# A change to a kernel

A Trainium2 kernel in raw Bass. Each change is traced through the code before it is run; then its result is given, and at the end why.

## The inputs

From the reference program:

~~~python
D_MODEL = 1024
BATCH = 1
SEQ = 2048
DEPTH = 1
N_MIXERS = 2
N_SSM_LAYERS = (DEPTH + N_MIXERS - 1) // N_MIXERS
N_ATTN_LAYERS = DEPTH // N_MIXERS
SSM_EXPAND = 2
SSM_D_INNER = SSM_EXPAND * D_MODEL
SSM_HEAD_DIM = 64
SSM_HEADS = SSM_D_INNER // SSM_HEAD_DIM
SSM_STATE = 128
SSM_GROUPS = 8
SSM_HEADS_PER_GROUP = SSM_HEADS // SSM_GROUPS
SSM_CONV = 4
SSM_CHUNK = 256
SSM_CONV_DIM = SSM_D_INNER + 2 * SSM_GROUPS * SSM_STATE
SSM_IN_DIM = SSM_D_INNER + SSM_CONV_DIM + SSM_HEADS
ATTN_HEADS = 16
ATTN_HEAD_DIM = D_MODEL // ATTN_HEADS
MOBA_BLOCK = 256
MOBA_TOPK = 3
Q_BLOCK = 128
N_EXPERTS = 32
N_EXPERT_GROUPS = 4
EXPERTS_PER_GROUP = N_EXPERTS // N_EXPERT_GROUPS
TOP_K = 2
D_EXPERT = 512
DEEPNORM_ALPHA = (2.0 * DEPTH) ** 0.25
DEEPNORM_BETA = (8.0 * DEPTH) ** -0.25
LN_EPS = 1e-5
RMS_EPS = 1e-5
NEG_INF = -1e30
kernel_name = "hybrid_ssd_moba_grouped_moe_deepnorm"
~~~

The reference program's inputs, by name, type and shape:

~~~text
x: float32 [1, 2048, 1024]
c: float32 [1, 1024]
w_ada: float32 [1, 1024, 6144]
b_ada: float32 [1, 6144]
ln_g: float32 [1, 2, 1024]
ln_b: float32 [1, 2, 1024]
ssm_w_in: float32 [1, 1024, 6176]
ssm_conv_w: float32 [1, 4, 4096]
ssm_conv_b: float32 [1, 4096]
ssm_dt_bias: float32 [1, 32]
ssm_a_log: float32 [1, 32]
ssm_d: float32 [1, 32]
ssm_norm_w: float32 [1, 2048]
ssm_w_out: float32 [1, 2048, 1024]
attn_w_qkv: float32 [0, 1024, 3072]
attn_w_o: float32 [0, 1024, 1024]
w_router: float32 [1024, 32]
b_router: float32 [32]
moe_w_gate: float32 [1, 32, 1024, 512]
moe_w_up: float32 [1, 32, 1024, 512]
moe_w_down: float32 [1, 32, 512, 1024]
~~~

## The kernel

This version passes the check below. Parts that the changes do not touch are left out, as marked.

~~~python
from contextlib import ExitStack
import concourse.bass as bass
from concourse import mybir
F32 = mybir.dt.float32
F32R = mybir.dt.float32r
I32 = mybir.dt.int32
ALU = mybir.AluOpType
ACT = mybir.ActivationFunctionType
AX = mybir.AxisListType
P = 128
D = 1024
SEQ = 2048
KK = D // P
TT = SEQ // P
# ... lines 15 to 23 left out
SUBS = SPAN // P
# ... lines 25 to 29 left out
TAPS = 4
# ... lines 31 to 37 left out
EPS = 1e-5
# ... lines 39 to 42 left out
def in_loop(i, low=0, high=1 << 30):
    return not isinstance(i, int) or low <= i < high
def constants(nc, k, ctx):
    block = ctx.enter_context(nc.Block())
    @block.gpsimd
    def _(pool):
# ... lines 49 to 53 left out
        nc.gpsimd.memset(k.negh[:], -0.5).then_inc(k.const_set, 1)
        nc.gpsimd.iota(k.tidx_i[:], pattern=[[1, P]], base=0, channel_multiplier=0).then_inc(k.const_set, 1)
        nc.gpsimd.iota(k.tok_i[:], pattern=[[P, TT]], base=0, channel_multiplier=1).then_inc(k.const_set, 1)
        nc.gpsimd.memset(k.eps[:], EPS).then_inc(k.const_set, 1)
# ... lines 58 to 80 left out
def mixer_steps(nc, k):
    with ExitStack() as ctx:
        sb, ps, sem = k.makers(ctx)
# ... lines 84 to 97 left out
        with ExitStack() as early:
            first, _, _ = k.makers(early)
            wring = [first(f"w_ada_ring{n}", [P, D]) for n in range(KK)]
        hm.append(sb("hm1", [P, 2, KK, SPAN], F32R))
        zero = sb("zero_rows", [P, GW])
        with ExitStack() as early:
# ... lines 104 to 106 left out
            with ExitStack() as earlier:
                c_tanh = k.makers(earlier)[0]("c_tanh", [P, D])
# ... lines 109 to 127 left out
        with ExitStack() as early:
            first, _, _ = k.makers(early)
            nv, e, u = (first(n, [P, GROUPS, SUBS * RH]) for n in "nv e u".split())
            row_end = first("row_end", [P, 2, GROUPS, SUBS * RH])
            dtb, al = first("dtb", [P, HEADS]), first("al", [P, HEADS])
        wada, csr = sb("w_ada_part", [P, D]), sb("cs_row", [P, D])
# ... lines 134 to 139 left out
        small_in, bias_in, bias_one, slice_done, slice_added, wdt_hi_s, wdt_lo_s = (sem(n) for n in (
            "small_in bias_in bias_one slice_done slice_added wdt_hi_s wdt_lo_s").split())
        slice_in = [sem(f"slice_in{n}") for n in range(KK)]
        x_in = [sem(f"x_in{n}") for n in range(XR)]
        full, hm_hi, hm_lo, piece_dt, al_done, dts_done, dt_tr, par_done, v_done, chain, act_chain, ac_mm, end_mm = (
            sem(n) for n in ("full hm_hi hm_lo piece_dt al_done dts_done dt_tr par_done v_done chain act_chain ac_mm "
                             "end_mm").split())
        row_ready, row_out = sem("row_ready"), sem("row_out")
        piece_out = [sem(f"piece_out{n}") for n in range(HR)]
        saved = [sem(f"saved{n}") for n in range(2)]
# ... lines 150 to 156 left out
        def heads_of(row):
            return row[:].rearrange("p (g r) -> p g r", g=GROUPS).unsqueeze(2).to_broadcast([P, GROUPS, SUBS, RH])
        def pieces_at(j):
            return () if j < 4 else (2 * j - 8, 2 * j - 7) if j < 8 else (j,)
        w_in = [sem(f"w_in{r}") for r in range(RAW)]
        hm_in = [sem(f"hm_in{b}") for b in range(2)]
        y_stored = [sem(f"y_stored{h}") for h in range(2)]
        c_in, c_th, csr_done, ada_in, ada_done = (sem(n) for n in "c_in c_th csr_done ada_in ada_done".split())
        (w_hi_s, w_lo_s, ac_in, zero_set, zero_out, proj, pj_read, halo, tap, th_done, silu, zmm, zth_done, zs_done,
         xs_tr, b_tr, g_mm, ymm, stmm, yn_tr, xs_out, bs_out, yt_out, diff, seg, ex, gm_done, wt, stm_done, st_done,
         t1_done, y_done, yn_done, sq_done, xdt_done, xend_done, xd_done, y3, gt, ms_done, rs_done) = (
             sem(n) for n in (
                 "w_hi_s w_lo_s ac_in zero_set zero_out proj pj_read halo tap th_done silu zmm zth_done zs_done "
                 "xs_tr b_tr g_mm ymm stmm yn_tr xs_out bs_out yt_out diff seg ex gm_done wt stm_done st_done "
                 "t1_done y_done yn_done sq_done xdt_done xend_done xd_done y3 gt ms_done rs_done").split())
# ... lines 172 to 177 left out
        def cols(j, a=0, n=SUBS):
# ... lines 179 to 182 left out
        def _(sp):
# ... lines 184 to 197 left out
            def rows(i):
# ... lines 199 to 205 left out
                sp.dma_start(dec[:].rearrange("p n t -> p (n t)"),
                             k.acd.rearrange("(i n) t -> i (n t)", i=STEPS)[(i % SPANS) * GROUPS + i // SPANS]
                             .partition_broadcast(P)).then_inc(ac_in, 16)
# ... lines 209 to 213 left out
            def ada_load(n):
# ... lines 215 to 220 left out
                sp.dma_start(wada[:], k.d["w_ada_t"][2 * D + n * P:2 * D + (n + 1) * P, :]).then_inc(ada_in, 16)
            def clear(g):
                n = MAXT // 2 // GROUPS
                sp.dma_start(k.ysd[(MAXT // 2 + n * g) * P:(MAXT // 2 + n * g + n) * P, :]
                             .rearrange("(p t) (q n) -> p (t q) n", p=P, n=GW),
                             zero[:].unsqueeze(1).to_broadcast([P, n * D // GW, GW])).then_inc(zero_out, 16)
# ... lines 227 to 242 left out
            sp.dma_start(csr[:], k.d["c_row"][0].partition_broadcast(P)).then_inc(c_in, 16)
# ... lines 244 to 299 left out
        def _(pool):
            def products(j, h):
                part = cols(j, 2 * h, 2)
# ... lines 303 to 327 left out
            def root(j, h):
                part = slice(2 * h, 2 * h + 2)
                pool.wait_ge(sq_done, 4 * j + 2 * h + 2)
                nc.gpsimd.tensor_tensor(ms[:, part], ss[:, part], k.eps[:], ALU.add).then_inc(ms_done, 1)
                pool.wait_ge(ms_done, 2 * j + h + 1)
                nc.gpsimd.tensor_tensor(rs[:, part], ms[:, part], k.negh[:], ALU.pow).then_inc(rs_done, 1)
# ... lines 334 to 531 left out
        def _(act):
# ... lines 533 to 545 left out
            def out_proj(i, m):
# ... lines 547 to 553 left out
                nc.scalar.activation(cv[m % 2][:], pj[m % 2][:], ACT.Identity, bias=par[:, TAPS:TAPS + 1],
                                     scale=par[:, TAPS - 1:TAPS]).then_inc(pj_read, 1)
# ... lines 556 to 581 left out
            def squares(j, h):
                act.wait_ge(gt, 2 * j + h + 1)
                if j:
                    act.wait_ge(ms_done, 2 * j + h - 1)
                for a in range(2 * h, 2 * h + 2):
                    nc.scalar.activation(t1[h][:, a % 2], xw[:, a], ACT.Square, scale=0.5 * GW ** -0.5,
                                         accum_out=ss[:, a:a + 1]).then_inc(sq_done, 1)
            def gates(i, h):
# ... lines 590 to 592 left out
                nc.scalar.activation(zs[i % 2][:, 2 * h:2 * h + 2].rearrange("p a n -> p (a n)"), pz[:], ACT.Tanh,
                                     scale=0.5).then_inc(zth_done, 1)
            def hm_high(b, first, last):
                for p in range(KK * b + first, KK * b + last):
                    kk = p % KK
                    if b != 1:
                        act.wait_ge(x_in[p % XR], 16 * (p // XR + 1))
                        act.wait_ge(slice_added, KK if b else kk + 1)
                        nc.scalar.activation(xq[p % XR][:], xq[p % XR][:], ACT.Identity, bias=mcol[:, kk:kk + 1],
                                             scale=mcol[:, KK + kk:KK + kk + 1]).then_inc(full, 1)
# ... lines 603 to 629 left out
            act.dma_start(dtb[:], k.d["dt_bias"].partition_broadcast(P)).then_inc(small_in, 16)
            act.dma_start(al[:], k.d["a_log"].partition_broadcast(P)).then_inc(small_in, 16)
            act.dma_start(k.drow[:], k.d["d_skip"].partition_broadcast(P)).then_inc(small_in, 16)
            act.wait_ge(c_in, 16)
            nc.scalar.activation(c_tanh[:], csr[:], ACT.Tanh, scale=0.5).then_inc(c_th, 1)
# ... lines 635 to 669 left out
            for i in range(1, STEPS + 1):
# ... lines 671 to 700 left out
                if j >= 0:
                    squares(j, 0)
                if here:
                    gates(i, 0)
                if j >= 0:
                    squares(j, 1)
# ... lines 707 to 717 left out
        def _(dve):
# ... lines 719 to 743 left out
            def gate_by_sigmoid(i, m):
                dve.wait_ge(th_done, CONV * i + m + 1)
                dst = (bx, cx[i % 2], x0, x1)[m]
                nc.vector.scalar_tensor_tensor(out=dst[:], in0=dst[:], scalar=1.0, in1=cv[m % 2][:], op0=ALU.add,
# ... lines 748 to 753 left out
            def segments(i):
                dve.wait_ge(ac_in, 16 * (i + 1))
                nc.vector.tensor_tensor(dec[:], dec[:], k.tab[:, 1, cols(i)].unsqueeze(2)
# ... lines 757 to 786 left out
            def combine(j, h):
                dve.wait_ge(ymm, SUBS * j + 2 * h + 2)
                if j:
                    dve.wait_ge(sq_done, 4 * j + 2 * h - 2)
                nc.vector.tensor_tensor(heads(t1[h], 0), yx[:].rearrange("p (n q) -> p n q", q=HD),
                                        k.tab[:, 2, cols(j, 2 * h, 2)].unsqueeze(2).to_broadcast([P, 2 * RH, HD]),
# ... lines 793 to 796 left out
            def normed(j, h):
                dve.wait_ge(rs_done, 2 * j + h + 1)
                for a in range(2 * h, 2 * h + 2):
                    nc.vector.tensor_scalar(xw[:, a], xw[:, a], rs[:, a:a + 1], None, ALU.mult).then_inc(yn_done, 1)
            def ada(n):
                dve.wait_ge(ada_in, 16 * (n + 1))
                nc.vector.tensor_tensor_reduce(out=wada[:], in0=wada[:], in1=csr[:], scale=1.0, scalar=0.0,
                                               op0=ALU.mult, op1=ALU.add, accum_out=k.ada[:, n:n + 1]
# ... lines 805 to 810 left out
            def ada_slice(n):
# ... lines 812 to 814 left out
                nc.vector.tensor_tensor_reduce(out=w[:], in0=w[:], in1=csr[:], scale=1.0, scalar=0.0, op0=ALU.mult,
                                               op1=ALU.add, accum_out=mcol[:, col:col + 1]).then_inc(slice_done, 1)
# ... lines 817 to 934 left out
            for i in range(1, STEPS + 1):
# ... lines 936 to 984 left out
                if j >= 0:
                    state(SUBS * j + 3)
                    combine(j, 1)
                    normed(j, 0)
# ... lines 989 to 995 left out
                if j >= 0:
                    normed(j, 1)
# ... lines 998 to 1000 left out
def out_projection(nc, k, lgP, first):
    with ExitStack() as ctx:
        sb, ps, sem = k.makers(ctx)
        HALF = YTILES // 2
        AHEAD = 6
        w_hi, w_lo = sb("wo_hi", [P, YTILES, D], F32R), sb("wo_lo", [P, YTILES, D], F32R)
        yraw = sb("yraw", [P, HALF, P])
        with ExitStack() as early:
            wraw = [k.makers(early)[0](f"wo_raw{b}", [P, D]) for b in range(4)]
        (yhi1, ylo1), (yhi0, ylo0) = ([sb(f"{n}{b}", [P, YTILES, P], F32R) for n in ("yhi", "ylo")] for b in (1, 0))
        yhi, ylo = (yhi0, yhi1), (ylo0, ylo1)
        r, h2, h2t = sb("r", [P, D]), sb("h2", [P, D]), sb("h2t", [P, KK, P])
        wr = sb("w_router", [P, KK, EXPERTS])
        bst, mv, ve, nmr = sb("bst", [P, 2, 6]), sb("mv", [P, 2]), sb("ve", [P, 1]), sb("nmr", [P, 1])
        rstd = sb("rstd", [P, 1])
# ... lines 1016 to 1018 left out
        m1, m2 = (sb(n, [P, EARLY * EGROUPS]) for n in "m1 m2".split())
# ... lines 1020 to 1022 left out
        position, total = first
# ... lines 1024 to 1027 left out
        wo_in = [sem(f"wo_in{b}") for b in range(AHEAD)]
        (bias_in, wo_hi_done, wo_lo_done, cols_ready, rows_tr, rows_out, rows_set, row_in, mix) = (sem(n) for n in (
            "bias_in wo_hi_done wo_lo_done cols_ready rows_tr rows_out rows_set row_in mix").split())
        eq = flat[:, 0:NE]
        gs, gh, i1 = (flat[:, (2 * E + n * EGROUPS) * EARLY:(2 * E + (n + 1) * EGROUPS) * EARLY] for n in range(3))
        rb_in, p_ready, exp_done, eq_ready, pos_mm, chain = (sem(n) for n in (
            "rb_in p_ready exp_q eq_ready pos_mm chain_q").split())
        (y_in, wr_in, hi_done, lo_done, o_mm, t_done, r_done, bn_done, mv_done, ve_done, rstd_done, nmr_done,
         xn_done, xa_out, ha_done, h2_done, h2_out, tr_done, ht_done, lg_mm, xm_done, xa_done) = (sem(n) for n in (
             "y_in wr_in yhi_done ylo_done o_mm t_done r_done bn_done mv_done ve_done rstd_done nmr_done "
             "xn_done xa_out ha_done h2_done h2_out trh_done ht_done lg_mm xm_done xa_done").split())
        x_in = sem("xo_in")
        block = ctx.enter_context(nc.Block())
        def loop(eng, step, extra=0):
            step(0, 0)
            step(1, 1)
            with eng.Fori(1, TT // 2 - 1) as h:
                step(2 * h, 0)
                step(2 * h + 1, 1)
            for i in range(TT - 2, TT + extra):
                step(i, i % 2)
# ... lines 1049 to 1053 left out
        def _(sp):
# ... lines 1055 to 1058 left out
            def load_y(i, half):
                if half or in_loop(i, 1):
                    sp.wait_ge(lo_done, 2 * i + half)
                sp.dma_start(yraw[:], k.ytd[bass.ds(i, 1)].rearrange("a p m t -> (a p) m t")
                             [:, half * HALF:(half + 1) * HALF, :]).then_inc(y_in, 16)
            def step(i, b):
                if in_loop(i, 0, TT - 1):
                    load_y(i + 1, 0)
                if not in_loop(i, 1):
                    sp.wait_ge(wo_lo_done, YTILES)
                if in_loop(i, 1):
                    sp.wait_ge(xa_out, 16 * i)
                sp.dma_start(r[:], k.d["x"].rearrange("(a p) n -> a p n", p=P)[bass.ds(i, 1)]
                             .rearrange("a p n -> (a p) n")).then_inc(x_in, 16)
                if in_loop(i, 0, TT - 1):
                    load_y(i + 1, 1)
# ... lines 1075 to 1080 left out
            for row, src in ((k.a1, "ln_g"), (k.b1, "ln_b")):
                sp.dma_start(row[:], k.d[src][0].partition_broadcast(P)).then_inc(row_in, 16)
            sp.wait_ge(rows_out, 16)
            for row, n in ((k.g1, 0), (k.b2, 1), (k.a2, 2)):
                sp.dma_start(row[:], k.adad[n].partition_broadcast(P)).then_inc(row_in, 16)
            sp.dma_start(wr[:], k.d["w_router"].rearrange("(kk p) e -> p kk e", p=P)).then_inc(wr_in, 16)
            sp.dma_start(rb[:], k.d["b_router"].partition_broadcast(P)).then_inc(rb_in, 16)
            loop(sp, step)
        @block.gpsimd
        def _(pool):
            def step(i, b):
                pool.wait_ge(ve_done, i + 1)
                nc.gpsimd.tensor_tensor(rstd[:], ve[:], k.negh[:, 0:1], ALU.pow).then_inc(rstd_done, 1)
                pool.wait_ge(xn_done, i + 1)
                pool.wait_ge(ha_done, i + 1)
                nc.gpsimd.tensor_tensor(r[:], r[:], k.a1[:], ALU.mult).then_inc(xm_done, 1)
                pool.wait_ge(xm_done, i + 1)
                nc.gpsimd.tensor_tensor(r[:], r[:], k.b1[:], ALU.add).then_inc(xa_done, 1)
            loop(pool, step)
        @block.tensor
        def _(pe):
# ... lines 1102 to 1128 left out
            def logits(j):
# ... lines 1130 to 1134 left out
                for kk in range(KK):
                    mm = nc.tensor.matmul(lgP[:, bass.ds(j * EXPERTS, EXPERTS)], h2t[:, kk, :], wr[:, kk, :],
                                          start=kk == 0, stop=kk == KK - 1)
                mm.then_inc(lg_mm, 1)
            def step(i, b):
                here, before = in_loop(i, 0, TT), in_loop(i, 1, TT + 1)
                if not in_loop(i, 1):
                    first_products()
                    return
                if here:
                    pe.wait_ge(lo_done, 2 * (i + 1))
                    if in_loop(i, 2):
                        pe.wait_ge(t_done, 2 * (i - 1))
                    products(b, 0)
                if isinstance(i, int) and i == TT:
                    rank(0, EARLY)
                if before:
                    turn(i - 1)
                if here:
                    products(b, 1)
                if before:
                    logits(i - 1)
            def rank(t0, t1):
# ... lines 1158 to 1164 left out
                for t in range(t0, t1):
# ... lines 1166 to 1170 left out
                    mm = nc.tensor.matmul(total[:, 0:E], k.ones[:], part, start=t == 0, stop=t == TT - 1,
# ... lines 1172 to 1175 left out
            loop(pe, step, 1)
            rank(EARLY, TT)
        @block.scalar
        def _(act):
# ... lines 1180 to 1184 left out
            def split(i, b):
                if not in_loop(i, 2):
                    act.wait_ge(wo_lo_done, YTILES)
                for half in range(2):
                    split_half(i, b, half)
            def high_w(m):
                act.wait_ge(wo_in[m % AHEAD], 16 * (m // AHEAD + 1))
                nc.scalar.activation(w_hi[:, m, :], wraw[m % AHEAD], ACT.Copy, scale=k.nwcol[:, m:m + 1]
                                     ).then_inc(wo_hi_done, 1)
            def step(i, b):
                j = i - 1
                if in_loop(j, 0, TT):
                    act.wait_ge(nmr_done, j + 1)
                    nc.scalar.activation(r[:], r[:], ACT.Identity, bias=nmr[:], scale=rstd[:]).then_inc(xn_done, 1)
                    act.wait_ge(h2_done, j + 1)
                    if in_loop(j, 1, TT):
                        act.wait_ge(h2_out, 16 * j)
                    act.dma_start(k.h2d[bass.ds(j * P, P), :], h2[:]).then_inc(h2_out, 16)
                    if in_loop(j, 1, TT):
                        act.wait_ge(lg_mm, j)
                    for n in range(2):
                        act.wait_ge(tr_done, 2 * j + n + 1)
                        nc.scalar.copy(h2t[:, 4 * n:4 * n + 4, :].rearrange("p q t -> p (q t)"), tp[n][:]
                                       ).then_inc(ht_done, 1)
                    if isinstance(j, int) and j == TT - 1:
                        power(1, TT - EARLY)
                    act.wait_ge(xa_done, j + 1)
                    act.dma_start(k.xad[bass.ds(j, 1)].rearrange("a p n -> (a p) n"), r[:]).then_inc(xa_out, 16)
                if in_loop(i, 0, TT - 1):
                    split(i + 1, 1 - b)
                if isinstance(i, int) and i == TT - 2:
                    power(0, EARLY)
# ... lines 1217 to 1231 left out
            loop(act, step, 1)
# ... lines 1233 to 1235 left out
        def _(dve):
# ... lines 1237 to 1249 left out
            def mix_rows():
                dve.wait_ge(row_in, 16 * 5)
# ... lines 1252 to 1259 left out
            def tile(j, jb):
# ... lines 1261 to 1269 left out
                nc.vector.scalar_tensor_tensor(out=r[:], in0=r[:], scalar=ALPHA, in1=h2[:], op0=ALU.mult,
                                               op1=ALU.add).then_inc(r_done, 1)
                dve.wait_ge(r_done, j + 1)
                for n in range(2):
                    nc.vector.bn_stats(bst[:, n, :], r[:, n * 512:(n + 1) * 512]).then_inc(bn_done, 1)
                dve.wait_ge(bn_done, 2 * (j + 1))
                dve.sem_inc(k.passed, 1)
                nc.vector.bn_aggr(mv[:], bst[:].rearrange("p a b -> p (a b)")).then_inc(mv_done, 1)
                dve.wait_ge(mv_done, j + 1)
                nc.vector.tensor_scalar(ve[:], mv[:, 1:2], EPS, None, ALU.add).then_inc(ve_done, 1)
                dve.wait_ge(rstd_done, j + 1)
                nc.vector.scalar_tensor_tensor(out=nmr[:], in0=mv[:, 0:1], scalar=-1.0, in1=rstd[:], op0=ALU.mult,
                                               op1=ALU.mult).then_inc(nmr_done, 1)
# ... lines 1283 to 1286 left out
            def step(i, b):
                if in_loop(i, 1):
                    tile(i - 1, 1 - b)
                if in_loop(i, 0, TT - 1):
                    low(i + 1, 1 - b)
                if not in_loop(i, 1):
                    mix_rows()
                if isinstance(i, int) and i == TT - 2:
                    choose(0, 0, EARLY)
# ... lines 1296 to 1307 left out
            def first_max(values, m, n, w, idx, hot):
# ... lines 1309 to 1313 left out
                link(v.tensor_reduce(idx, c, AX.X, ALU.min))
                link(v.tensor_scalar(idx, idx, float(EPG), None, ALU.add))
                link(v.tensor_tensor(hot, along(k.tidx[:, 0:w], n, w), over(idx, n, w), ALU.is_equal))
            def choose(r, t0, n):
# ... lines 1318 to 1324 left out
                ga, gb = k.gate_a[:, t0:t0 + n], k.gate_b[:, t0:t0 + n]
# ... lines 1326 to 1345 left out
                for a, g in ((a1, ga), (a2, gb)):
                    link(v.tensor_tensor(a, a, hot, ALU.mult))
                    link(v.tensor_reduce(g, rows(a, EGROUPS), AX.X, ALU.add))
                link(v.tensor_tensor(s, ga, gb, ALU.add))
                link(v.reciprocal(s, s))
                for g in (ga, gb):
                    link(v.tensor_tensor(g, g, s, ALU.mult))
            dve.wait_ge(bias_in, 16)
            for cols, one in ((slice(0, KK), 1.0), (slice(KK, 2 * KK), 0.0), (slice(2 * KK, 4 * KK), 1.0)):
                nc.vector.scalar_tensor_tensor(out=k.ada[:, cols], in0=k.ada[:, cols], scalar=one,
                                               in1=adab[:, cols], op0=ALU.add, op1=ALU.add
# ... lines 1357 to 1363 left out
            loop(dve, step, 1)
            choose(1, EARLY, TT - EARLY)
            dve.wait_ge(pos_mm, 2)
def experts(nc, k, first):
    with ExitStack() as ctx:
        sb, ps, sem = k.makers(ctx)
# ... lines 1370 to 1375 left out
        ix = [sb(f"ix{b}", [P, 1], I32) for b in range(2)]
        xg = [sb(f"xg{b}", [P, D]) for b in range(2)]
# ... lines 1378 to 1380 left out
        ye = [sb(f"ye{b}", [P, D]) for b in range(2)]
        g2 = sb("g2", [P, D])
        E = EXPERTS
        nt_i, lp_i = sb("nt_i", [P, E], I32), sb("lp_i", [1, 1], I32)
        nt, end, base, cmp = (sb(n, [P, E]) for n in "nt end base cmp".split())
        slf, pf, tf = (sb(n, [P, 2 * TT]) for n in "slf pf tf".split())
        sl_i, p_i, t_i = (sb(n, [P, 2 * TT], I32) for n in "sl_i p_i t_i".split())
        tok1, before = sb("tok1", [P, TT]), sb("before", [P, 1])
# ... lines 1389 to 1393 left out
        position, total = first
        gp, up, hp = ps("gp_e", [P, 512]), ps("up_e", [P, 512]), ps("hp_e", [P, 512])
        yp = [ps(f"yp{n}", [P, 512]) for n in range(2)]
        ids_ready, ids_mm, lanes_done, marks_done, te_done, te_mm, table_ready, g2_in, chain = (sem(n) for n in (
            "ids_ready ids_mm lanes_done marks_done te_done te_mm table_ready g2_in chain_d").split())
        loaded = [sem(f"w_loaded{q}") for q in range(PIECES)]
        hi_done = [sem(f"w_hi_done{q}") for q in range(PIECES)]
        lo_done = [sem(f"w_lo_done{q}") for q in range(PIECES)]
        used = [sem(f"w_used{q}") for q in range(PIECES)]
        x_in = [sem(f"xg_in{b}") for b in range(2)]
        ye_out = [sem(f"ye_out{b}") for b in range(2)]
        (ix_ready, x_tr, xt_hi_done, xt_lo_done, th_done, a_done, h_done, h_tr, ht_hi_done, ht_lo_done, ye_done) = (
            sem(n) for n in ("ix_ready x_tr xt_hi_done xt_lo_done the_done a_done h_done h_tr ht_hi_done ht_lo_done "
                             "ye_done").split())
        block = ctx.enter_context(nc.Block())
        def loop(eng, step):
            eng.wait_ge(table_ready, 1)
            last = eng.value_load(k.last_pair[0:1, 0:1], min_val=TT - 1, max_val=MAXT // 2 - 1)
            step(0, 0)
            step(1, 1)
            with eng.Fori(1, last + 1) as q:
                step(2 * q, 0)
                step(2 * q + 1, 1)
            return last
        @block.sync
        def _(sp):
            def load(t, pieces):
                if in_loop(t, 1):
                    e = sp.value_load(k.tile_expert[0:1, bass.ds(t, 1)], min_val=0, max_val=EXPERTS - 1)
                    fresh = sp.value_load(k.fresh[0:1, bass.ds(t, 1)], min_val=0, max_val=1)
                else:
                    e = 0
                for q in pieces:
                    if q < GU:
                        w = k.d["w_gate" if q < 2 else "w_up"][bass.ds(e, 1)]
                        w = w.rearrange("e (kk p) f -> p (e kk) f", p=P)[:, (q % 2) * 4:(q % 2) * 4 + 4, :]
                    else:
                        w = k.d["w_down"][bass.ds(e, 1)]
                        w = w.rearrange("e (kk p) f -> p (e kk) f", p=P)[:, :, (q - GU) * 512:(q - GU + 1) * 512]
                    if in_loop(t, 1):
                        sp.wait_ge(lo_done[q], t)
                        sp.dma_start(raw[q][:], w, cond=fresh > 0).then_inc(loaded[q], 16)
                    else:
                        sp.dma_start(raw[q][:], w).then_inc(loaded[q], 16)
            def step(t, b):
                load(t + 1, range(GU))
                if in_loop(t, 1):
                    load(t, range(GU, PIECES))
            load(0, range(PIECES))
            sp.dma_start(g2[:], k.adad[3].partition_broadcast(P)).then_inc(g2_in, 16)
            sp.wait_ge(x_in[0], 16)
            loop(sp, step)
        def low_part(eng, v, q, t):
            if in_loop(t, 1):
                eng.wait_ge(used[q], t)
            eng.wait_ge(hi_done[q], t + 1)
            v.tensor_tensor(lo[q][:], raw[q][:], hi[q][:].bitcast(F32), ALU.subtract).then_inc(lo_done[q], 1)
        @block.gpsimd
        def _(pool):
            def fetch(t, b):
                if in_loop(t, 2):
                    pool.wait_ge(x_tr, 2 * (t - 1))
                    pool.sem_inc(k.passed, 1)
                nc.gpsimd.tensor_copy(ix[b][:], k.ids[:, bass.ds(t, 1)]).then_inc(ix_ready, 1)
                pool.wait_ge(ix_ready, t + 1)
                pool.sem_inc(k.passed, 1)
                nc.gpsimd.indirect_dma_start(out=xg[b][:], out_offset=None, in_=k.h2d[:],
                                             in_offset=bass.IndirectOffsetOnAxis(ap=ix[b][:], axis=0)
                                             ).then_inc(x_in[b], 16)
            def step(t, b):
                fetch(t + 2, b)
                low_part(pool, nc.gpsimd, 3, t + 1)
                if in_loop(t, 1):
                    low_part(pool, nc.gpsimd, 5, t)
            pool.wait_ge(ids_ready, 1)
            pool.sem_inc(k.passed, 1)
            fetch(0, 0)
            fetch(1, 1)
            low_part(pool, nc.gpsimd, 3, 0)
            low_part(pool, nc.gpsimd, 5, 0)
            last = loop(pool, step)
            for b in range(2):
                pool.wait_ge(x_in[b], 16 * (last + 2))
                pool.sem_inc(k.passed, 1)
        @block.tensor
        def _(pe):
# ... lines 1480 to 1504 left out
            def step(t, b):
                pe.wait_ge(xt_lo_done, 2 * (t + 1))
                if in_loop(t, 1):
                    pe.wait_ge(h_done, t)
                for q in range(GU):
                    pe.wait_ge(lo_done[q], t + 1)
                    products(gp if q < 2 else up, xt_hi, xt_lo, 4 * (q % 2), q, q % 2 == 0, q % 2 == 1)
                turn(t + 1, 1 - b)
                if in_loop(t, 1):
                    down(t - 1)
                pe.wait_ge(h_done, t + 1)
                if in_loop(t, 1):
                    pe.wait_ge(ht_lo_done, t)
                for q in range(FQ):
                    tr = nc.tensor.transpose(hp[:, q * P:(q + 1) * P], h[:, q * P:(q + 1) * P], k.ident[:])
                tr.then_inc(h_tr, 1)
# ... lines 1521 to 1533 left out
            last = loop(pe, step)
            down(2 * last + 1)
        @block.scalar
        def _(act):
# ... lines 1538 to 1549 left out
            def store(t, b):
                act.wait_ge(ye_done, 2 * (t + 1))
                act.dma_start(k.ysd[bass.ds(t * P, P), :], ye[b][:]).then_inc(ye_out[b], 16)
            def step(t, b):
                high_part(0, t + 1)
                act.wait_ge(used[1], t + 1)
                if in_loop(t, 1):
                    act.wait_ge(a_done, t)
                nc.scalar.activation(th[:], gp[:], ACT.Tanh, scale=0.5).then_inc(th_done, 1)
                for q in range(1, GU):
                    high_part(q, t + 1)
                xt_high(t + 1)
                if in_loop(t, 1):
                    high_part(GU, t)
                act.wait_ge(h_tr, t + 1)
                if in_loop(t, 1):
                    act.wait_ge(used[PIECES - 1], t)
                nc.scalar.activation(ht_hi[:].rearrange("p q t -> p (q t)"), hp[:], ACT.Copy, scale=0.5
                                     ).then_inc(ht_hi_done, 1)
                if in_loop(t, 1):
                    high_part(GU + 1, t)
                    store(t - 1, 1 - b)
# ... lines 1572 to 1574 left out
            last = loop(act, step)
            store(2 * last + 1, 1)
            for b in range(2):
                act.wait_ge(ye_out[b], 16 * (last + 1))
                act.sem_inc(k.passed, 1)
        @block.vector
        def _(dve):
# ... lines 1582 to 1595 left out
            def step(t, b):
                low_part(dve, nc.vector, 0, t + 1)
                dve.wait_ge(th_done, t + 1)
                if in_loop(t, 1):
                    dve.wait_ge(h_done, t)
                nc.vector.scalar_tensor_tensor(out=a[:], in0=th[:], scalar=1.0, in1=gp[:], op0=ALU.add,
                                               op1=ALU.mult).then_inc(a_done, 1)
                low_part(dve, nc.vector, 1, t + 1)
                low_part(dve, nc.vector, 2, t + 1)
                dve.wait_ge(a_done, t + 1)
                dve.wait_ge(used[GU - 1], t + 1)
                if in_loop(t, 1):
                    dve.wait_ge(h_tr, t)
                nc.vector.tensor_tensor(h[:], a[:], up[:], ALU.mult).then_inc(h_done, 1)
                xt_low(t + 1)
                if in_loop(t, 1):
                    result(t - 1, 1 - b, 0)
                low_part(dve, nc.vector, GU, t)
                if in_loop(t, 1):
                    result(t - 1, 1 - b, 1)
                dve.wait_ge(ht_hi_done, t + 1)
                if in_loop(t, 1):
                    dve.wait_ge(used[PIECES - 1], t)
                nc.vector.scalar_tensor_tensor(out=ht_lo[:].rearrange("p q t -> p (q t)"), in0=hp[:], scalar=0.5,
                                               in1=ht_hi[:].rearrange("p q t -> p (q t)").bitcast(F32),
                                               op0=ALU.mult, op1=ALU.subtract).then_inc(ht_lo_done, 1)
# ... lines 1622 to 1633 left out
            link(v.tensor_scalar(nt_i[:], total[:, 0:E], float(P - 1), None, ALU.add))
# ... lines 1635 to 1647 left out
            count[0] += 3
            dve.wait_ge(chain, count[0])
            v.tensor_copy(pf[:], p_i[:]).then_inc(chain, 1)
            v.tensor_copy(tf[:], t_i[:]).then_inc(chain, 1)
            count[0] += 2
            dve.wait_ge(chain, count[0])
            for c in range(2):
                own = slice(c * TT, (c + 1) * TT)
                link(v.tensor_tensor(marks[c][:], along(k.tidx[:, 0:NTAB], TT, NTAB), over(tf[:, own], TT, NTAB),
                                     ALU.is_equal))
                v.tensor_tensor(marks[c][:], marks[c][:], over(tok1[:], TT, NTAB), ALU.mult).then_inc(marks_done, 1)
                for n in range(2):
                    half = pf[:, c * TT + 8 * n:c * TT + 8 * n + 8]
                    v.tensor_tensor(lanes[c][n], along(k.tidx[:], 8, P), over(half, 8, P), ALU.is_equal
                                    ).then_inc(lanes_done, 1)
            link(v.tensor_scalar(cmp[:], end[:], k.tok[:, 0:1], None, ALU.is_le))
            link(v.tensor_reduce(te[:, 0:1], cmp[:], AX.X, ALU.add))
            link(v.tensor_scalar(before[:], k.tok[:, 0:1], -1.0, None, ALU.add))
            link(v.tensor_scalar(cmp[:], end[:], before[:], None, ALU.is_le))
            link(v.tensor_reduce(te[:, 1:2], cmp[:], AX.X, ALU.add))
            link(v.tensor_scalar(te[:], te[:], float(E - 1), None, ALU.min))
            v.tensor_tensor(te[:, 1:2], te[:, 0:1], te[:, 1:2], ALU.not_equal).then_inc(te_done, 1)
            link(v.tensor_scalar(lp_i[:], end[0:1, E - 1:E], -1.0, None, ALU.add))
            link(v.tensor_scalar(k.last_pair[0:1, :], lp_i[:], 1, None, ALU.arith_shift_right))
            low_part(dve, nc.vector, 0, 0)
            low_part(dve, nc.vector, 1, 0)
            dve.wait_ge(ids_mm, 1)
            v.tensor_scalar(k.ids[:], yp[0][:, 0:NTAB], -1.0, 0.0, ALU.add, ALU.max).then_inc(ids_ready, 1)
            dve.wait_ge(te_mm, 1)
            link(v.tensor_copy(k.tile_expert[0:1, :], yp[1][0:1, 0:NTAB]))
            v.tensor_copy(k.fresh[0:1, :], yp[1][0:1, P:P + NTAB]).then_inc(table_ready, 1)
            xt_low(0)
            low_part(dve, nc.vector, 2, 0)
            for c, slots in enumerate((k.slot_a, k.slot_b)):
                link(v.tensor_copy(slots[:], sl_i[:, c * TT:(c + 1) * TT]))
            dve.wait_ge(g2_in, 16)
            last = loop(dve, step)
            for n in range(2):
                result(2 * last + 1, 1, n)
# ... lines 1687 to 1818 stand in the diff
        self.used, self.semaphores = [], ctx
        def scratch(name, shape, dt=F32):
            return nc.dram_tensor(name, shape, dt, kind="Internal").ap()
        self.hmd = scratch("hm_parts", (SPANS, P, 2 * KK * SPAN))
        self.acd = scratch("acum_rows", (TT * HEADS, P))
        self.ytd = scratch("y_t", (TT, P, YTILES, P))
        self.xad = scratch("alpha_x1", (TT, P, D))
        self.h2d = scratch("hm2", (SEQ, D))
        self.adad = scratch("ada_rows_d", (4, D))
        self.ysd = scratch("expert_out", (MAXT * P, D))
        sb, _, sem = self.makers(ctx)
        self.ident = sb("ident", [P, P])
        self.ones = sb("ones", [P, P])
        self.mask = sb("mask", [P, P])
        self.last_row = sb("last_row", [P, P])
        self.below = sb("below", [P, P])
        self.negh = sb("negh", [P, 2])
        self.eps = sb("eps", [P, 2])
        self.tidx = sb("tidx", [P, P])
        self.tok = sb("tok", [P, TT])
        self.tidx_i = sb("tidx_i", [P, P], I32)
        self.tok_i = sb("tok_i", [P, TT], I32)
        self.ada = sb("ada_cols", [P, 4 * KK])
        self.par = sb("par", [P, GROUPS, CONV * (TAPS + 1)])
        self.drow = sb("drow", [P, HEADS])
        self.nwcol = sb("nwcol", [P, YTILES])
        self.const_set = sem("const_set")
        self.passed = sem("passed")
    def later(self):
        sb, _, _ = self.makers(self.ctx)
        self.oh1, self.oh2 = sb("oh1", [P, TT * EXPERTS]), sb("oh2", [P, TT * EXPERTS])
        self.gate_a, self.gate_b = sb("gate_a", [P, TT]), sb("gate_b", [P, TT])
        self.slot_a, self.slot_b = sb("slot_a", [P, TT], I32), sb("slot_b", [P, TT], I32)
        self.tile_expert = sb("tile_expert", [P, NTAB], I32)
        self.fresh = sb("fresh", [P, NTAB], I32)
        self.last_pair = sb("last_pair", [P, 1], I32)
        self.ids = sb("ids", [P, NTAB], I32)
    def makers(self, ctx):
        nc = self.nc
        return (lambda name, shape, dt=F32: ctx.enter_context(nc.sbuf_tensor(name, shape, dt)),
                lambda name, shape: ctx.enter_context(nc.psum_tensor(name, shape, F32)),
# ... lines 1860 to 1863 left out
def program(nc, d, out, stop=9):
    with ExitStack() as ctx:
# ... lines 1866 to 1874 left out
        if stop > 1:
            with ExitStack() as ctx2:
                sb, ps, _ = k.makers(ctx2)
                first = [ps(f"op0{n}", [P, 512]) for n in range(2)]
                with ExitStack() as ctx3:
                    sb, ps, _ = k.makers(ctx3)
                    lgP = ps("lgP", [P, TT * EXPERTS])
                    k.g1, k.a1, k.b1, k.a2, k.b2 = (sb(n, [P, D]) for n in "g1 a1 b1 a2 b2".split())
# ... lines 1883 to 1888 left out
def laid_out(inputs):
# ... lines 1890 to 1897 left out
    r = {
        "x": a["x"][0], "x_t": a["x"][0].T, "w_ada_t": a["w_ada"][0].T, "c_row": a["c"],
        "b_ada_cols": a["b_ada"][0].reshape(6 * KK, P).T,
        "ln_g": a["ln_g"][0], "ln_b": a["ln_b"][0], "w_in": a["ssm_w_in"][0], "conv_par": par,
# ... lines 1902 to 1907 left out
def kernel(**inputs):
# ... lines 1909 to 1916 left out
    out = nc.dram_tensor("out", (SEQ, D), F32, kind="ExternalOutput").ap()
    program(nc, d, out)
    r = _run(nc, [arrays], core_ids=[0])
    return _np.asarray(r.results[0]["out"]).reshape(1, SEQ, D)
~~~

## The check

Each version is built for the chip and then run in the instruction-level simulator with its race detector on. The run must end, and the outputs must be finite and agree with the reference within bounds. A version can fail by a data race, a semaphore race, a deadlock, NaN or inf, wrong values, a read of memory that it has not written, or a refusal by the build. The simulator fills memory that was never written with NaN and refuses most reads of bytes that still belong to an earlier tile.

## Change 1, to the kernel above

~~~diff
--- before.py
+++ after.py
@@ -1687,132 +1687,118 @@
 def output(nc, k, out):
     with ExitStack() as ctx:
         sb, ps, sem = k.makers(ctx)
-        R = 4
+        R = 8
         lng, lnb = (sb(n, [P, D]) for n in "lng2 lnb2".split())
-        ia, ib = [sb(f"ia{s}", [P, 1], I32) for s in range(R)], [sb(f"ib{s}", [P, 1], I32) for s in range(R)]
-        ga, gb = [sb(f"ga{s}", [P, 1]) for s in range(R)], [sb(f"gb{s}", [P, 1]) for s in range(R)]
-        ya, yb = [sb(f"ya{s}", [P, D]) for s in range(R)], [sb(f"yb{s}", [P, D]) for s in range(R)]
-        xa = [sb(f"xa{s}", [P, D]) for s in range(R)]
-        m, r, o = ([sb(f"{n}{b}", [P, D]) for b in range(2)] for n in ("m_", "r_", "o_"))
-        bst, mv, ve, nmr = sb("bst2", [P, 2, 6]), sb("mv2", [P, 2]), sb("ve2", [P, 1]), sb("nmr2", [P, 1])
-        rstd = sb("rstd2", [P, 1])
-        (row_in, cols, mg_done, ms_done, r_done, bn_done, mv_done, ve_done,
-         rstd_done, nmr_done, n_done, og_done, o_done) = (sem(n) for n in (
-             "row_in cols mg_done msum_done r2_done bn2 mv2s ve2s rstd2s nmr2s "
-             "n_done og_done o_done").split())
+        ya, yb, xa = ([sb(f"{n}{s}", [P, D]) for s in range(R)] for n in ("ya", "yb", "xa"))
+        r, o = ([sb(f"{n}{b}", [P, D]) for b in range(2)] for n in ("r_", "o_"))
+        sq = sb("sq2", [P, D])
+        total, nmean, spread, rstd = ([sb(f"{n}{b}", [P, 1]) for b in range(2)] for n in (
+            "sum2", "nmean", "spread", "rstd2"))
+        ve = sb("ve2", [P, 1])
+        (row_in, mg_done, ms_done, r_done, nm_done, sq_done, ve_done, rstd_done, og_done, o_done) = (
+            sem(n) for n in ("row_in mg_done msum_done r2_done nm_done sq2_done ve2s rstd2s og_done o_done").split())
         ya_in, yb_in, xa_in = ([sem(f"{n}{s}") for s in range(R)] for n in ("ya_in", "yb_in", "xa_in"))
         stored = [sem(f"stored{b}") for b in range(2)]
         block = ctx.enter_context(nc.Block())
-        def loop(eng, step, extra=0):
-            for i in range(R):
-                step(i, i)
-            with eng.Fori(1, TT // R - 1) as q:
-                for s in range(R):
-                    step(R * q + s, s)
-            for i in range(TT - R, TT + extra):
-                step(i, i % R)
         @block.sync
         def _(sp):
-            for row, src in ((lng, k.d["ln_g"][1]), (lnb, k.d["ln_b"][1])):
-                sp.dma_start(row[:], src.partition_broadcast(P)).then_inc(row_in, 16)
-            def load(i, s):
-                if in_loop(i, R):
+            def load(i):
+                if i >= R:
                     sp.wait_ge(r_done, i - R + 1)
-                sp.dma_start(xa[s][:], k.xad[bass.ds(i, 1)].rearrange("a p n -> (a p) n")).then_inc(xa_in[s], 16)
-            def step(i, s):
-                if in_loop(i, 1):
-                    sp.wait_ge(o_done, i)
-                    b = (s - 1) % 2
-                    sp.dma_start(out[bass.ds((i - 1) * P, P), :], o[b][:]).then_inc(stored[b], 16)
-                if in_loop(i, 0, TT - R + 1):
-                    load(i + R - 1, (s + R - 1) % R)
-            for i in range(R - 1):
-                load(i, i)
-            loop(sp, step, 1)
+                sp.dma_start(xa[i % R][:], k.xad[i]).then_inc(xa_in[i % R], 16)
+            for i in range(R):
+                load(i)
+                if i == 1:
+                    for row, src in ((lng, k.d["ln_g"][1]), (lnb, k.d["ln_b"][1])):
+                        sp.dma_start(row[:], src.partition_broadcast(P)).then_inc(row_in, 16)
+            for i in range(TT):
+                sp.wait_ge(o_done, i + 1)
+                sp.dma_start(out[i * P:(i + 1) * P, :], o[i % 2][:]).then_inc(stored[i % 2], 16)
+                if i + R < TT:
+                    load(i + R)
             for b in range(2):
                 sp.wait_ge(stored[b], 16 * TT // 2)
         @block.gpsimd
         def _(pool):
-            def fetch(i, s):
-                if in_loop(i, R):
+            def fetch(i):
+                if i >= R:
                     pool.wait_ge(ms_done, i - R + 1)
                     pool.sem_inc(k.passed, 1)
-                for dst, src in ((ia, k.slot_a), (ib, k.slot_b), (ga, k.gate_a), (gb, k.gate_b)):
-                    nc.gpsimd.tensor_copy(dst[s][:], src[:, bass.ds(i, 1)]).then_inc(cols, 1)
-                pool.wait_ge(cols, 4 * (i + 1))
-                pool.sem_inc(k.passed, 1)
-                for idx, y, arrived in ((ia, ya, ya_in), (ib, yb, yb_in)):
-                    nc.gpsimd.indirect_dma_start(out=y[s][:], out_offset=None, in_=k.ysd[:],
-                                                 in_offset=bass.IndirectOffsetOnAxis(ap=idx[s][:], axis=0)
-                                                 ).then_inc(arrived[s], 16)
-            def step(i, s):
-                if in_loop(i, 1):
-                    pool.wait_ge(ve_done, i)
-                    if in_loop(i, 2):
-                        pool.wait_ge(n_done, i - 1)
-                    nc.gpsimd.tensor_tensor(rstd[:], ve[:], k.negh[:, 0:1], ALU.pow).then_inc(rstd_done, 1)
-                if in_loop(i, 0, TT - R + 1):
-                    fetch(i + R - 1, (s + R - 1) % R)
-            for i in range(R - 1):
-                fetch(i, i)
-            loop(pool, step, 1)
+                for slots, y, arrived in ((k.slot_a, ya, ya_in), (k.slot_b, yb, yb_in)):
+                    nc.gpsimd.indirect_dma_start(out=y[i % R][:], out_offset=None, in_=k.ysd[:],
+                                                 in_offset=bass.IndirectOffsetOnAxis(ap=slots[:, i:i + 1], axis=0)
+                                                 ).then_inc(arrived[i % R], 16)
+            for i in range(R):
+                fetch(i)
+            for i in range(TT):
+                pool.wait_ge(ve_done, i + 1)
+                if i >= 2:
+                    pool.wait_ge(o_done, i - 1)
+                nc.gpsimd.tensor_tensor(rstd[i % 2][:], ve[:], k.negh[:, 0:1], ALU.pow).then_inc(rstd_done, 1)
+                if i + R < TT:
+                    fetch(i + R)
         @block.scalar
         def _(act):
-            def step(i, s):
-                b = s % 2
-                if in_loop(i, 0, TT):
-                    act.wait_ge(ya_in[s], 16 * (i // R + 1))
-                    act.wait_ge(cols, 4 * (i + 1))
-                    if in_loop(i, 2):
-                        act.wait_ge(r_done, i - 1)
-                    nc.scalar.activation(m[b][:], ya[s][:], ACT.Copy, scale=ga[s][:]).then_inc(mg_done, 1)
-                if in_loop(i, 1):
-                    act.wait_ge(nmr_done, i)
-                    nc.scalar.activation(r[1 - b][:], r[1 - b][:], ACT.Identity, bias=nmr[:], scale=rstd[:]
-                                         ).then_inc(n_done, 1)
-            loop(act, step, 1)
+            def scaled(i):
+                s = i % R
+                act.wait_ge(ya_in[s], 16 * (i // R + 1))
+                nc.scalar.activation(ya[s][:], ya[s][:], ACT.Copy, scale=k.gate_a[:, i:i + 1]).then_inc(mg_done, 1)
+            def squares(i):
+                act.wait_ge(nm_done, i + 1)
+                if i >= 1:
+                    act.wait_ge(sq_done, i)
+                if i >= 2:
+                    act.wait_ge(ve_done, i - 1)
+                nc.scalar.activation(sq[:], r[i % 2][:], ACT.Square, bias=nmean[i % 2][:],
+                                     accum_out=spread[i % 2][:]).then_inc(sq_done, 1)
+            scaled(0)
+            for i in range(TT):
+                if i + 1 < TT:
+                    scaled(i + 1)
+                squares(i)
         @block.vector
         def _(dve):
+            def summed(i):
+                s, b = i % R, i % 2
+                dve.wait_ge(mg_done, i + 1)
+                dve.wait_ge(yb_in[s], 16 * (i // R + 1))
+                nc.vector.scalar_tensor_tensor(out=ya[s][:], in0=yb[s][:], scalar=k.gate_b[:, i:i + 1], in1=ya[s][:],
+                                               op0=ALU.mult, op1=ALU.add).then_inc(ms_done, 1)
+                dve.wait_ge(ms_done, i + 1)
+                dve.wait_ge(xa_in[s], 16 * (i // R + 1))
+                if i >= 2:
+                    dve.wait_ge(og_done, i - 1)
+                    dve.wait_ge(nm_done, i - 1)
+                nc.vector.tensor_tensor_reduce(out=r[b][:], in0=ya[s][:], in1=xa[s][:], scale=1.0, scalar=0.0,
+                                               op0=ALU.add, op1=ALU.add, accum_out=total[b][:]).then_inc(r_done, 1)
+                dve.wait_ge(r_done, i + 1)
+                nc.vector.tensor_scalar(nmean[b][:], total[b][:], -1.0 / D, None, ALU.mult).then_inc(nm_done, 1)
+            def variance(i):
+                dve.wait_ge(sq_done, i + 1)
+                if i:
+                    dve.wait_ge(rstd_done, i)
+                nc.vector.tensor_scalar(ve[:], spread[i % 2][:], 1.0 / D, EPS, ALU.mult, ALU.add).then_inc(ve_done, 1)
+            def normed(i):
+                b = i % 2
+                if i >= 2:
+                    dve.wait_ge(stored[b], 16 * (i // 2))
+                nc.vector.scalar_tensor_tensor(out=o[b][:], in0=r[b][:], scalar=nmean[b][:], in1=lng[:], op0=ALU.add,
+                                               op1=ALU.mult).then_inc(og_done, 1)
+            def finished(i):
+                dve.wait_ge(og_done, i + 1)
+                dve.wait_ge(rstd_done, i + 1)
+                nc.vector.scalar_tensor_tensor(out=o[i % 2][:], in0=o[i % 2][:], scalar=rstd[i % 2][:], in1=lnb[:],
+                                               op0=ALU.mult, op1=ALU.add).then_inc(o_done, 1)
+            summed(0)
             dve.wait_ge(row_in, 32)
-            def step(i, s):
-                b = s % 2
-                if in_loop(i, 0, TT):
-                    dve.wait_ge(mg_done, i + 1)
-                    dve.wait_ge(yb_in[s], 16 * (i // R + 1))
-                    nc.vector.scalar_tensor_tensor(out=m[b][:], in0=yb[s][:], scalar=gb[s][:], in1=m[b][:],
-                                                   op0=ALU.mult, op1=ALU.add).then_inc(ms_done, 1)
-                if in_loop(i, 1):
-                    dve.wait_ge(rstd_done, i)
-                    if in_loop(i, 2):
-                        dve.wait_ge(n_done, i - 1)
-                    nc.vector.scalar_tensor_tensor(out=nmr[:], in0=mv[:, 0:1], scalar=-1.0, in1=rstd[:],
-                                                   op0=ALU.mult, op1=ALU.mult).then_inc(nmr_done, 1)
-                if in_loop(i, 0, TT):
-                    dve.wait_ge(ms_done, i + 1)
-                    dve.wait_ge(xa_in[s], 16 * (i // R + 1))
-                    if in_loop(i, 2):
-                        dve.wait_ge(og_done, i - 1)
-                    nc.vector.tensor_tensor(r[b][:], m[b][:], xa[s][:], ALU.add).then_inc(r_done, 1)
-                    dve.wait_ge(r_done, i + 1)
-                    if in_loop(i, 1):
-                        dve.wait_ge(mv_done, i)
-                    for n in range(2):
-                        nc.vector.bn_stats(bst[:, n, :], r[b][:, n * 512:(n + 1) * 512]).then_inc(bn_done, 1)
-                    dve.wait_ge(bn_done, 2 * (i + 1))
-                    if in_loop(i, 1):
-                        dve.wait_ge(nmr_done, i)
-                    dve.sem_inc(k.passed, 1)
-                    nc.vector.bn_aggr(mv[:], bst[:].rearrange("p a b -> p (a b)")).then_inc(mv_done, 1)
-                    dve.wait_ge(mv_done, i + 1)
-                    nc.vector.tensor_scalar(ve[:], mv[:, 1:2], EPS, None, ALU.add).then_inc(ve_done, 1)
-                if in_loop(i, 1):
-                    dve.wait_ge(n_done, i)
-                    if in_loop(i, 3):
-                        dve.wait_ge(stored[1 - b], 16 * ((i - 1) // 2))
-                    nc.vector.tensor_tensor(o[1 - b][:], r[1 - b][:], lng[:], ALU.mult).then_inc(og_done, 1)
-                    dve.wait_ge(og_done, i)
-                    nc.vector.tensor_tensor(o[1 - b][:], o[1 - b][:], lnb[:], ALU.add).then_inc(o_done, 1)
-            loop(dve, step, 1)
+            for i in range(TT):
+                normed(i)
+                if i + 1 < TT:
+                    variance(i)
+                    summed(i + 1)
+                else:
+                    variance(i)
+                finished(i)
 class Kit:
     def __init__(self, nc, d, ctx):
         self.nc, self.d, self.ctx = nc, d, ctx
~~~

### Trace

1. The diff, in order.
 - `R` goes from 4 to 8. `ia/ib/ga/gb`, `m_`, `bst`, `mv`, `nmr` and the semaphores `cols`, `bn_done`, `mv_done`, `nmr_done`, `n_done` go. `sq`, `total[2]`, `nmean[2]`, `spread[2]`, `rstd[2]`, `nm_done` and `sq_done` come. `ve` stays single.
 - The `Fori` loop is unrolled into Python loops over TT = 16.
 - Sync: loads `xa[i % 8]`, stores `o[i % 2]`.
 - Pool: gathers straight from `slots[:, i:i + 1]` into `ya/yb`, then writes `rstd`.
 - Scalar: scales `ya` in place and sums squares of `r + nmean` into `spread`.
 - Vector: `summed`, `variance`, `normed`, `finished`.

2. Space. The [P, D] tiles are 24 in the rings, 2 `r`, 2 `o`, `sq`, `lng`, `lnb`: 31 of 4 KiB, 124 KiB. The Kit tiles printed are mostly 512-byte squares plus `oh1/oh2` at 2 KiB each. That is far under the limit of about 208 KiB. Semaphores here go from 27 to 36. The makers' lines are left out, but the growth is small.

3. Sync queue. For i = 0..7 `load(i)` has no wait, since all slots are fresh. At trip 0 it waits `o_done` 1, stores `o[0]`, then `load(8)` waits `r_done` 1. `xa[0]` is read only by the reduce of `summed(0)`, which increments `r_done`, so `sp.wait_ge(r_done, i - R + 1)` orders the overwrite. At trip 7 `load(15)` waits `r_done` 8, and trips 8..15 load nothing. Stores per parity: 8, so 128 = `16 * TT // 2`. `row_in` receives 32 and the wait asks the full 32.

4. Is the gather into `ya[s]` early? `fetch(8)` waits `ms_done` 1, but `ya[0]` is now also read by the reduce, whose increment is `r_done`. That wait alone would be too weak. Before it, however, Pool executed `pool.wait_ge(ve_done, i + 1)` with i = 0. `ve_done` 1 follows `sq_done` 1, which follows Scalar's `nm_done` 1, which follows Vector's `r_done` 1. The reduce is complete, and the same chain holds for `fetch(15)` at trip 7.

5. Gather indices. `k.slot_a` is int32 [P, 16] and one column is [P, 1]; the old code copied columns because the index was a register. The slots and gates are written in the experts block, ahead of this block. The offsets are now read by Pool's descriptor generation from bytes that nobody rewrites.

6. Scalar engine. `scaled(i)` waits the full `ya_in[s]` count: 16 for i = 0..7, 32 for 8..15. It writes in place; Vector waits `mg_done` i+1. `squares(i)` waits `nm_done` i+1, so `r` and `nmean` have landed. The rewrite of `sq` is held by `act.wait_ge(sq_done, i)`. `spread[i % 2]` was last read by `variance(i-2)`, increment number i-1 of `ve_done`, and that is the value waited.

7. Pool `rstd[i % 2]`. The last reader is `finished(i-2)`, which makes `o_done` i-1, exactly the value waited. `ve` is single: `variance(i)` waits `rstd_done` i, so the previous read is done.

8. Vector, overwrites first. For i = 2, `summed(2)` rewrites `r[0]`: `normed(0)` read it (`og_done` 1, waited) and `squares(0)` read it (`sq_done` 1, waited in `variance(0)`). `total[0]` was read by the first `nmean` op, and `nm_done` 1 is waited. `normed(2)` rewrites `o[0]` after `stored[0]` 16, which follows `o_done` 1. All ordered.

9. Vector, reads after writes. `summed(i)`: `ya` is written, then `dve.wait_ge(ms_done, i + 1)` precedes the reduce; `total` is written, then `dve.wait_ge(r_done, i + 1)` precedes `nmean`. `finished(i)` waits `og_done` i+1 before reading `o` and `rstd_done` i+1 before reading `rstd`. `variance(i)` waits `sq_done` i+1.

10. That leaves `nmean[b]` read by `normed(i)`. Who waits for `nm_done` i+1 on Vector? First trip: `summed(0)` ends with `nc.vector.tensor_scalar(nmean[b][:], total[b][:], -1.0 / D, ...)`, increment 1 of `nm_done`. Next comes `dve.wait_ge(row_in, 32)`, which counts two row DMAs and says nothing about a Vector op. Then `normed(0)`, with i < 2 and so no wait, issues `scalar=nmean[b][:]`. The [P, 1] scalar is read by the very next Vector instruction with no wait on its producer.

11. Could queue order suffice? The Trainium skill, on the Vector engine's DRAIN, says it does not make a same-engine read after write safe, and measures a [P, 1] statistic used as the next op's scalar being read stale with no semaphore between. That is this shape.

12. Middle trip: `summed(5)` writes `nmean[1]`, increment 6. Then `finished(4)` waits `og_done` 5 and `rstd_done` 5, both reachable from tile 4 alone. Then `normed(5)` waits `stored[1]` 32, the store of tile 3. None implies `nm_done` 6; Scalar's `squares(5)` waits for it, but Vector learns of that only through `sq_done` 6 in `variance(5)`, after the read. In `summed(5)` the Vector wait on `nm_done` is for 4. Last trip, i = 15: waits reach `og_done` 15, `rstd_done` 15 and `stored[1]` 112, and again not `nm_done` 16. One Vector op now stands between, but no semaphore.

13. Do other edges cover it? `r_done` i+1 precedes the `nmean` write, so it cannot. `ms_done` is earlier still. The hole exists on every trip.

14. Deadlock: `summed(0)` needs only loads; `variance(0)` needs `squares(0)`, whose preceding `scaled(1)` needs `ya_in[1]`, prefetched. `scaled(8)` needs `fetch(8)`, which needs `ve_done` 1. `finished(i)` needs Pool, and Pool at trip i needs `o_done` i-1, already past. No cycle appears.

15. Arithmetic: `total` is the sum, `nmean` is -mean, the square sum of `r - mean` over D plus EPS is raised to -0.5, and the output is `(r - mean) * lng * rstd + lnb`. This is the right normalisation, so values would agree when `nmean` has landed.

16. Weighing. Space, gathers, ring reuse, counts and formula close. The unordered read of `nmean[0]` by `normed(0)` straight after its write is certain on every schedule and is met on the first tile. The forecast is a data race on SBUF between two Vector instructions.

Verdict before the run: it fails with a data race (chance of passing: 9 in 100).

### Result

The version failed with a data race.

~~~text
RaceCondition: Single-core race (core 0)
READ(nmean0) without proper synchronization with prior op WRITE(nmean0) which is DVE instruction #2541, but this READ is only synchronized with DVE instructions through #2540.
Prior Instruction I-20520 : DVE TensorScalarPtr wait:S[r2_done]>=1 out=[dt.float32@nmean0_set:[[1, 128], [1, 1]]] in=[dt.float32@sum20_set:[[1, 128], [1, 1]], -0.0009765625] op0=AluOpType.mult reverse0=False op1=AluOpType.bypass reverse1=False apply_transpose=False is_tensor_scalar_addr=False is_scalar_tensor_tensor=False is_tensor_tensor_scan=False negate_second_output=False  update:S[nm_done]++1
Current Instruction I-20522 : DVE TensorScalarPtr wait:S[row_in]>=32 out=[dt.float32@o_0_set:[[1024, 128], [1, 1024]]] in=[dt.float32@r_0_set:[[1024, 128], [1, 1024]], dt.float32@nmean0_set:[[1, 128], [1, 1]], dt.float32@lng2_set:[[1024, 128], [1, 1024]]] op0=AluOpType.add reverse0=False op1=AluOpType.mult reverse1=False apply_transpose=False is_tensor_scalar_addr=False is_scalar_tensor_tensor=True is_tensor_tensor_scan=False negate_second_output=False  update:S[og_done]++1
~~~

## Trying a fix

Step 10 found this fault: instruction I-20520 is the `nmean[0]` write of `summed(0)` (#2541), and I-20522 is `normed(0)`, synchronized only through #2540 by `r2_done`. `normed` needs `nm_done` at `i + 1`; waiting there covers every tile, including the cases of step 12.

~~~diff
--- before.py
+++ after.py
@@ -1781,4 +1781,5 @@
             def normed(i):
                 b = i % 2
+                dve.wait_ge(nm_done, i + 1)
                 if i >= 2:
                     dve.wait_ge(stored[b], 16 * (i // 2))
~~~

`summed(i)` makes increment `i + 1` of `nm_done` earlier on the same queue, so the new wait orders the scalar read on all 16 tiles and cannot deadlock. No tile or semaphore is added. The reuse of `r`, `nmean`, `total`, `spread` and `o` stays ordered by existing waits. What remains is a fault hidden behind this race, most likely in the gathers that now take a strided index column. Chance of passing: 88 in 100.

The patched version passed the check.

The run confirms that the wait closes the reported race and that the check finds no second fault behind it, the strided index columns included; the patched version was not run on a chip. The patch cures the fault and gives up only the freedom to issue `normed` before its `nmean` has landed. The end of `summed` would also serve, but there the wait would hold up `finished` too. With the patch, `dve.wait_ge(nm_done, i - 1)` in `summed` is redundant.

## Why change 1 failed

Issue order on the Vector engine does not order a read after a write. The Trainium skill's Vector engine page gives this rule. Before the change `dve.wait_ge(mv_done, i + 1)` guarded the statistic on Vector.

A chip is exposed at the first trip, though this op pair, with a possibly stalling `row_in` wait between, was not measured. On later trips `finished` stands between, and the page found that one intervening Vector op removed the stale read.

The trace in hindsight. The forecast was right, and the run of the patched version bears out step 10, which decided it by asking which Vector wait covers `nm_done` i+1.

One statement in step 5 is false: "The slots and gates are written in the experts block". Only the slots are: `link(v.tensor_copy(slots[:], sl_i[:, c * TT:(c + 1) * TT]))`. The gates `k.gate_a` and `k.gate_b` are written by `choose` in `out_projection`. Both still precede `output`, so the verdict is unchanged; the calls that set this order stand in left-out lines. In step 14, "`summed(0)` needs only loads" is not exact: it also waits `mg_done` 1 from Scalar's `scaled(0)`, which itself waits only for the gather into `ya[0]`, so no cycle follows.

The counts of 31 tiles and 124 KiB, 27 to 36 semaphores, and `stored[1]` 32 and 112 recount correctly. Step 2 rests partly on left-out lines; the passing run settles space.

To carry over. When a Vector op reads what an earlier Vector op wrote, such as a [P, 1] statistic used as a scalar, look ahead of the read for an explicit drain or for a Vector wait that implies the write is complete, such as one on the write's own semaphore at the count that it makes (here `nm_done` i+1), or on an increment that another engine makes only after waiting for that count (here `sq_done` i+1). A wait on the statistic's input, or a wait by another engine that Vector does not learn of before the read, does not cover it.
